# A change to a kernel

A Trainium2 kernel in raw Bass. Each change is traced through the code before it is run; then its result is given, and at the end why.

## The inputs

From the reference program:

~~~python
D_MODEL = 2048
BATCH = 1
SEQ = 512
DEPTH = 1
SB_HEADS = 8
SB_HEAD_DIM = 128
SB_WIDTH = SB_HEADS * SB_HEAD_DIM
SB_BLOCK = 128
HG_HEADS = 8
HG_KEY_DIM = 128
HG_VAL_DIM = 128
HG_K_WIDTH = HG_HEADS * HG_KEY_DIM
HG_V_WIDTH = HG_HEADS * HG_VAL_DIM
HG_CHUNK = 64
IN_COLS = 3 * SB_WIDTH + 2 * HG_K_WIDTH + 2 * HG_V_WIDTH + 2 * D_MODEL
D_FF = 5632
CONV_WIDTH = 3
EPS = 1e-6
kernel_name = "hybrid_stickbreaking_hgrn2_convffn"
_drawn_inputs = setup_inputs
def setup_inputs(seed: int = 0) -> dict:
    key = jax.random.key(seed)
    ks = jax.random.split(key, 16)
    f32 = jnp.float32
    nrm = lambda k, shape, s: jax.random.normal(k, shape, f32) * s
    return {
        "x": nrm(ks[0], (BATCH, SEQ, D_MODEL), 1.0),
        "g_mix": 1.0 + nrm(ks[1], (DEPTH, D_MODEL), 0.02),
        "w_in": nrm(ks[2], (DEPTH, D_MODEL, IN_COLS), D_MODEL ** -0.5),
        "g_q": 1.0 + nrm(ks[3], (DEPTH, SB_HEAD_DIM), 0.02),
        "g_k": 1.0 + nrm(ks[4], (DEPTH, SB_HEAD_DIM), 0.02),
        "lb_logits": nrm(ks[5], (DEPTH + 1, HG_K_WIDTH), 0.5),
        "g_hg_out": 1.0 + nrm(ks[6], (DEPTH, HG_VAL_DIM), 0.02),
        "p_a": nrm(ks[7], (DEPTH, SB_WIDTH, D_MODEL), SB_WIDTH ** -0.5),
        "p_b": nrm(ks[8], (DEPTH, HG_V_WIDTH, D_MODEL), HG_V_WIDTH ** -0.5),
        "w_o": nrm(ks[9], (DEPTH, D_MODEL, D_MODEL), D_MODEL ** -0.5),
        "g_ffn": 1.0 + nrm(ks[10], (DEPTH, D_MODEL), 0.02),
        "w_up": nrm(ks[11], (DEPTH, D_MODEL, 2 * D_FF), D_MODEL ** -0.5),
        "conv_w": nrm(ks[12], (DEPTH, CONV_WIDTH, 2 * D_FF), CONV_WIDTH ** -0.5),
        "conv_b": nrm(ks[13], (DEPTH, 2 * D_FF), 0.02),
        "w_down": nrm(ks[14], (DEPTH, D_FF, D_MODEL), D_FF ** -0.5),
    }
def setup_inputs(seed=0):
    import zlib
    import numpy as np
    out = dict(_drawn_inputs(seed))
    spreads = {}
    factors = {'g_mix': 4.102,
     'g_q': 28.393,
     'g_k': 26.674,
     'lb_logits': 2.908,
     'g_hg_out': 8.0,
     'g_ffn': 13.263,
     'conv_b': 13.085}
    for name, (base, spread) in spreads.items():
        noise = np.random.default_rng([zlib.crc32(name.encode()), seed]).standard_normal(out[name].shape)
        drawn = base * np.exp(spread * noise) if base else spread * noise
        out[name] = __import__('jax').numpy.asarray(drawn.astype(out[name].dtype))
    for name, factor in factors.items():
        out[name] = (out[name] * factor).astype(out[name].dtype)
    return out
~~~

## The kernel

This version passes the check below. Parts that the changes do not touch are left out, as marked.

~~~python
import numpy as np
import concourse.bass as bass
from concourse import mybir
F32 = mybir.dt.float32
F32R = mybir.dt.float32r
I32 = mybir.dt.int32
ALU = mybir.AluOpType
ACT = mybir.ActivationFunctionType
P = 128
SEQ = 512
DM = 2048
KT = DM // P
HEADS = 8
# ... lines 14 to 18 left out
UK = 8
UC = UK * P
WSLOTS = 4
# ... lines 22 to 34 left out
GATES = 2 * KT
GATE_TILES = 8
GATE_PAIRS = (GATES - GATE_TILES) // 2
PAIR_SLOTS = GATE_PAIRS * (KT // 2)
START_G = UNITS1
START_P = START_G + 2 * GATE_TILES
START2 = START_P + PAIR_SLOTS
RAWS, PLACES = 3, 3
START3 = START2 + UNITS2
START4 = START3 + UNITS3
HALF = SEQ // 2
KP = KT // 2
# ... lines 47 to 49 left out
WC = 7 * P
# ... lines 51 to 79 left out
NPRE, NGATE, BATCH = 24, PAIR_SLOTS // 2, 12
LANES = 3
# ... lines 82 to 86 left out
assert END == min(part[1] for t in TABLE[START_F[-1] + CYCLE:] for part in t[1])
assert [d for d, c in DOWNS] == list(range((len(GROUPS_F) - 1) * KT + 8))
S4, A12, A22, A11, S1, S3, S2 = range(7)
B21, B22, B11, T1, T3, T2, T4 = range(7)
PRODUCTS = [(A11, B11, 0, 0), (S2, T2, 0, 1), (A12, B21, 1, 0), (S4, B22, 1, 1),
            (A22, T4, 2, 0), (S1, T1, 2, 1), (S3, T3, 3, 0)]
DVE_STEPS4 = 7
# ... lines 94 to 99 stand in the diff
ROW = [0, 512, 896, 1152, 1280]
P_MIX, P_FFN, P_CONV = 0, KT, 2 * KT
P_LB0 = P_CONV + 2 * FT * 4
P_LB1 = P_LB0 + HEADS
P_GQ = P_LB1 + HEADS
P_GK, P_GH = P_GQ + 1, P_GQ + 2
# ... lines 106 to 117 left out
def build_program(nc, x_t, wstream, wgates, wslots, wfirst, params, out_t):
# ... lines 119 to 121 left out
    T = SEQ * 4
    def sb(name, cols, at, dt=F32):
        return nc.alloc_sbuf_tensor_at(name, [P, cols], dt, offset=base + at)
    w_raw = [sb(f"w_raw{j}", UC, 8 * UC * j) for j in range(WSLOTS)]
    w_lo = [sb(f"w_lo{j}", UC, 8 * UC * j, F32R) for j in range(WSLOTS)]
    w_hi = [sb(f"w_hi{j}", UC, 8 * UC * j + 4 * UC, F32R) for j in range(WSLOTS)]
    g_raw = [sb(f"g_raw{j}", WC, 4 * WC * j) for j in range(RAWS)]
    g_hi = [sb(f"g_hi{j}", WC, 4 * WC * (RAWS + 2 * j), F32R) for j in range(PLACES)]
    g_lo = [sb(f"g_lo{j}", WC, 4 * WC * (RAWS + 2 * j + 1), F32R) for j in range(PLACES)]
    assert 4 * WC * (RAWS + 2 * PLACES) <= 8 * WSLOTS * UC
    R1 = 12 * WSLOTS * UC
    R2 = R1 + 2 * KT * T
    R3 = R2 + KT * T
    R4 = R3 + KT * T
    u_hi = sb("u_hi", KT * SEQ, R1, F32R)
    u_lo = sb("u_lo", KT * SEQ, R1 + KT * T, F32R)
    m_hi = sb("m_hi", KT * SEQ, R1, F32R)
    m_raw = sb("m_raw", KT * SEQ, R1 + KT * T)
    m_lo = sb("m_lo", KT * SEQ, R1 + KT * T, F32R)
    x_in = sb("x_in", KT * SEQ, R2)
    y_raw = sb("y_raw", KT * SEQ, R2)
    y_lo = sb("y_lo", KT * SEQ, R2, F32R)
    x_sq = sb("x_sq", KT * SEQ, R3)
    y_hi = sb("y_hi", KT * SEQ, R3, F32R)
    NZ = ROW[4]
# ... lines 147 to 159 left out
    qn_hi, qn_lo = sb("qn_hi", SEQ, 32 * 1024, F32R), sb("qn_lo", SEQ, 32 * 1024 + T, F32R)
    kn_hi, kn_lo = (sb(n, 2 * P, 32 * 1024 + 2 * T + j * 8 * P, F32R) for j, n in enumerate(("kn_hi", "kn_lo")))
    assert 2 * T + 16 * P <= 8 * NP
    S = sb("S", NB * SEQ, at)
    cq = sb("cq", 6 * P, at + NB * T)
    kc = sb("kc", SEQ, at + NB * T + 4 * 6 * P)
    pre = sb("pre", SEQ, at + NB * T + 4 * 6 * P + T)
    suf = sb("suf", SEQ, at + NB * T + 4 * 6 * P + 2 * T)
    assert at + NB * T + 4 * 6 * P + 3 * T <= R4
    tile = [R4 + j * T for j in range(12)]
    qn, kn, v_in, v_tok = (sb(n, SEQ, tile[j]) for j, n in enumerate(("qn", "kn", "v_in", "v_tok")))
    sq, ms, rs, tmp, r_tok, og = (sb(n, SEQ, tile[4 + j]) for j, n in
                                  enumerate(("sq", "ms", "rs", "tmp", "r_tok", "og")))
    TOP = ROW[2]
    S_hi, S_lo = sb("S_hi", TOP, 40 * 1024, F32R), sb("S_lo", TOP, 40 * 1024 + 4 * TOP, F32R)
    v_hi2, v_lo2 = sb("v_hi2", 2 * P, 40 * 1024 + 8 * TOP, F32R), sb("v_lo2", 2 * P, tile[3], F32R)
    assert 8 * TOP + 8 * P <= 8 * 1024
    sq_lo = sb("sq_lo", SEQ, tile[4], F32R)
    sq_hi = sb("sq_hi", SEQ, 32 * 1024 + 8 * NP, F32R)
    t_at = [R3 + j * 4 * T for j in range(4)] + [32 * 1024, 40 * 1024, tile[0], tile[4]]
# ... lines 180 to 185 stand in the diff
    hb = [sb(f"hb{j}", SEQ, tile[10 + j]) for j in range(2)]
    c0 = R4 + 12 * T
    lmask = sb("lmask", 64 + len(SUB) * VC4, c0)
    c1 = c0 + 4 * (64 + len(SUB) * VC4)
    ident = sb("ident", P, c1)
    ntri_r = sb("ntri_r", P, c1 + 4 * P, F32R)
# ... lines 192 to 196 left out
    ring_at = [0, 7 * K, 14 * K, 21 * K, R1 + 46 * K, R1 + 53 * K]
    w4_two = [sb(f"w4_two{j}", 4 * WC, ring_at[2 * j]) for j in range(RING // 2)]
    w4_raw = [w4_two[j // 2][:, 2 * WC * (j % 2):2 * WC * (j % 2) + WC] for j in range(RING)]
    w4_lo = [sb(f"w4_lo{j}", WC, a, F32R) for j, a in enumerate(ring_at)]
    w4_hi = [sb(f"w4_hi{j}", WC, a + 4 * WC, F32R) for j, a in enumerate(ring_at)]
    VC = 7 * HALF
    kp_at = [R2 + 8 * VC * j for j in range(4)] + [32 * K, R1, R1 + 32 * K, R1 + 14 * K]
# ... lines 204 to 209 left out
    gu_sum, gv_sum, gg_sum = sb("gu_sum", HALF, c0), sb("gv_sum", HALF, c0 + T // 2), sb("gg_sum", SEQ, c0 + T)
# ... lines 211 to 240 left out
    banks = nc.alloc_psum_tensor("bank", [P, 8 * SEQ], F32)
    bank = [banks[:, j * SEQ:(j + 1) * SEQ] for j in range(8)]
# ... lines 243 to 248 left out
    w_hi_ready, w_ready = sem("w_hi_ready"), sem("w_ready")
    unit_done = sem("unit_done")
    tile_out = sem("tile_out")
# ... lines 252 to 260 left out
    sq_hi_ready, sq_ready, ssq_done, ms_ready, rs_ready = (
# ... lines 262 to 273 left out
    u_raw_ready, t_hi_ready, t_kp_ready = sem("u_raw_ready"), sem("t_hi_ready"), sem("t_kp_ready")
    gw_step, gw_sums, gate_step = sem("gw_step"), sem("gw_sums"), sem("gate_step")
    sums_step = [[sem(f"sums_step{j}_{lane}") for lane in range(LANES)] for j in range(4)]
    gate_stored = [sem(f"gate_stored{j}") for j in range(2)]
# ... lines 278 to 288 left out
    p1_ready, up_out, first_out, a_ready, dve4_step = (
        sem("p1_ready"), sem("up_out"), sem("first_out"), sem("a_ready"), sem("dve4_step"))
    early_done, low_copied, drained = sem("early_done"), sem("low_copied"), sem("drained")
# ... lines 292 to 331 left out
    def own_blocks(t):
        a = t[:, 4 * P:4 * P + 1]
        first = bass.AP(tensor=a.tensor, offset=a.offset, ap=[list(a.ap[0]), [3 * P, 2], [1, 2 * P]])
# ... lines 335 to 343 left out
    def halves(t, m, c=SEQ):
        return t[:, 0:c].rearrange("p (g two r) -> p g two r", two=2, r=m)
# ... lines 346 to 348 left out
        return Z[2 * (s % 2) + b // 2]
    def stage_mask(s, t):
        _, at_, width = KINDS[t - 1]
        return lmask[:, 64 + s * VC4 + at_:64 + s * VC4 + at_ + width]
    def sub_columns(s, t, half):
        m = SUB[s]
# ... lines 355 to 362 stand in the diff
        return t[:, j * P:(j + n) * P]
    def part(t, j, n=1):
        return t[:, j * HALF:(j + n) * HALF]
    def wide(f):
        return f >= WIDE
    def bank_halves(j0, j1, half):
        return banks[:, j0 * SEQ:j1 * SEQ].rearrange("p (b a c) -> p b a c", a=2, c=HALF)[:, :, half, :]
    def part_list(t, n):
        return t[:, 0:n * HALF].rearrange("p (b c) -> p b c", c=HALF)
    def down_bank(d):
        if d >= END:
            return bank[2 + d % GROUP]
        return bank[(7, 0, 1, 7)[d % GROUP] if wide(d // GROUP + 2) else GROUP + d % GROUP]
    with nc.Block() as block:
        @block.sync
        def _(sp_):
# ... lines 379 to 406 left out
            with sp_.Fori(1, START_P // WSLOTS) as r:
                for slot in range(WSLOTS):
                    sp_.wait_ge(unit_done, r * WSLOTS + (slot + 1))
# ... lines 410 to 412 left out
            for j in range(PAIR_SLOTS):
                raw = j % RAWS
                if j < RAWS:
                    sp_.wait_ge(unit_done, WSLOTS + START_P - (3, 3, 2)[j])
                else:
                    sp_.wait_ge(w_ready, START_P + j - RAWS + 1)
# ... lines 419 to 422 left out
            for slot in range(WSLOTS):
                if slot == 0:
                    sp_.wait_ge(w_ready, START2 - 1)
# ... lines 426 to 447 left out
            for e in range(d + 1 - STAGES, d + 1):
                _, done, value = stage_of(e)
# ... lines 450 to 461 left out
        def _(pool):
# ... lines 463 to 489 left out
            def first_sums(stage_, batch):
# ... lines 491 to 493 left out
                for n in range(batch * BATCH, (batch + 1) * BATCH):
                    done = sums_step[stage_][n % LANES]
# ... lines 496 to 550 left out
            for d, c in DOWNS[:-LAST]:
                buf, done, _ = stage_of(d)
                pool.wait_ge(down_out, GROUP + d + 1)
                pool.dma_start(out_t[:, c * SEQ:(c + 1) * SEQ], buf[:, :], accum_op=ALU.add).then_inc(done, 16)
                while seen < (d if d < END else d - END_STAGES + 2):
                    _, done, value = stage_of(seen)
# ... lines 557 to 559 left out
            for d in range(seen, len(DOWNS) - LAST):
                _, done, value = stage_of(d)
                pool.wait_ge(done, value)
        @block.scalar
        def _(act):
# ... lines 565 to 630 left out
            def head_steps(i, hh, p):
# ... lines 632 to 675 left out
                if p == 7 + 3 * late:
                    act.wait_ge(sp_ready, per(1, 1))
                    act.wait_ge(later_ready, per(1, 1))
                    act.activation(sp_hi[:, :], sp[:, :], ACT.Copy).then_inc(sp_hi_ready, 1)
# ... lines 680 to 692 left out
                if p == 11 + 2 * late:
                    act.wait_ge(mix_done, per(2, 1))
                    act.activation(cols(y_raw, per(1, 0)), misc_a[:, :], ACT.Copy).then_inc(act_step, 1)
                    steps.n += 1
                if p == 12 + late:
                    values(2)
                    act.wait_ge(prod_ready, per(2, 2))
                    act.activation(prod_hi[:, :], prod[:, :], ACT.Copy).then_inc(prod_hi_ready, 1)
# ... lines 701 to 704 left out
                if p == 16 + late:
# ... lines 706 to 708 left out
                    act.activation(S[:, 2 * SEQ + 3 * P:3 * SEQ], Z[3][:, 2 * P:3 * P],
                                   ACT.Copy).then_inc(cross_ready, 1)
# ... lines 711 to 734 left out
            for i in range(HEADS // HEADS_PER_BODY):
                phase1_body(i)
            def gate_hi(j):
                if j % 2 == 0:
                    act.wait_ge(g_raw_in[j % RAWS], 16 * (j // RAWS + 1))
                else:
                    act.wait_ge(gw_sums, j // 2 + 1)
                act.wait_ge(unit_done, WSLOTS + START_P + ((-1, 0, 0)[j] if j < PLACES else j - PLACES + 1))
# ... lines 743 to 751 stand in the diff
            YC = GROUP * SEQ
            def y_high(c):
                if c == 0:
                    steps.wait()
                if c == 2:
                    act.wait_ge(yb_ready, HEADS)
                act.wait_ge(unit_done, gate_unit(GATE_PAIRS - 2) + c + 1)
                act.activation(y_hi[:, c * YC:(c + 1) * YC], y_raw[:, c * YC:(c + 1) * YC],
                               ACT.Copy).then_inc(y_hi_ready, 1)
            for u in range(2 * GATE_TILES):
                if u + LEAD < 2 * GATE_TILES:
                    split_ahead(START_G, 0, 0, u)
                if u == 2 * GATE_TILES - 1:
                    gate_hi(0)
                if u == 0:
                    load_tables(EXP_LN_SET)
                head_steps(HEADS // HEADS_PER_BODY, -1, HEAD_UNITS + u)
# ... lines 769 to 776 stand in the diff
                    gate_hi(j + 2)
                else:
# ... lines 779 to 784 stand in the diff
                    y_high((j - (PAIR_SLOTS - KP)) // 2)
            gate_p1(GATE_PAIRS - 1)
            load_tables(SIGMOID_SET)
            with act.Fori(0, KT // 2) as i:
                for c in range(2):
                    for p in range(2):
# ... lines 791 to 794 left out
                        if p == 1:
                            act.wait_ge(m_raw_ready, i * 2 + (c + 1))
                            act.activation(cols(m_hi, i * 2 + c), cols(m_raw, i * 2 + c),
                                           ACT.Copy).then_inc(m_hi_ready, 1)
            def tile3(c):
                i = c // 2
                act.wait_ge(tile_out, 2 + TILES3 + c + 1)
# ... lines 802 to 807 left out
            def hi_kp(i):
                act.wait_ge(t_ready, KP + i + 1)
                act.activation(v_hi[i][:, 0:3 * HALF], v_raw[i % 3][:, 0:3 * HALF], ACT.Copy)
                act.activation(v_hi[i][:, 3 * HALF:VC], t_raw[:, :], ACT.Copy).then_inc(v_hi_ready, 1)
            def hi_slot(n):
                if exists(n):
# ... lines 814 to 819 left out
                    act.activation(w4_hi[ring][:, 0:width], w4_raw[ring][:, 0:width], ACT.Copy).then_inc(w4_hi_ready, 1)
# ... lines 821 to 829 left out
            act.wait_ge(unit_done, WSLOTS + START4 - 2)
# ... lines 831 to 836 left out
            def p1_copy(n, f):
# ... lines 838 to 841 left out
                elif f > 0:
                    act.wait_ge(up_out, 1)
                b0 = 4 * (f == 1)
                act.activation(g_sum[:, 0:HALF], bank[b0][:, 0:HALF], ACT.Copy).then_inc(p1_ready, 1)
            def low_halves(f, late):
                if late:
                    act.wait_ge(slot_done, START_F[f] + KP)
                    act.wait_ge(s_raw_ready, f)
# ... lines 850 to 856 stand in the diff
            def n_since(n, f):
                return n - (START_F[f] + KP)
            def conv_term(n, f, which):
                fn = f
                act.wait_ge(a_ready, fn * 2 + (which + 1))
                if f > 0:
                    act.wait_ge(s_raw_ready, fn)
                at_ = fn * 4 + (P_CONV + 4 * FT * which)
# ... lines 865 to 869 left out
            def s_high(n, f):
                act.wait_ge(s_raw_ready, (f + 1))
                act.activation(s_hi[f % 8][:, :], s_raw[f % 8][:, :], ACT.Copy).then_inc(s_hi_ready, 1)
            def take_down(n, d, slots_done):
# ... lines 874 to 878 left out
                act.activation(stage_of(d)[0][:, :], down_bank(d)[:, :], ACT.Copy).then_inc(down_out, 1)
            act.sem_inc(down_out, GROUP)
            def position(n):
# ... lines 882 to 894 left out
                if at_ == 1:
                    act.wait_ge(sumsq_ready, 2)
                    act.activation(h_sq_hi[:, :], og[:, :], ACT.Copy).then_inc(x_sq_ready, 1)
                if at_ == 2:
                    act.wait_ge(unit_done, WSLOTS + START4)
# ... lines 900 to 964 left out
        def _(dve):
# ... lines 966 to 1070 left out
            def stage4(s):
# ... lines 1072 to 1074 left out
                V = xl[:, at_ + SEQ:at_ + STAGE4].rearrange("p (b c) -> p b c", b=NB)
                one, two, three_ = (V[:, :, o:o + w].rearrange("p b (g i r) -> p b g i r", g=g, r=m)
# ... lines 1077 to 1299 left out
            def low_first():
                dve.wait_ge(sq_hi_ready, 3)
                dve.tensor_tensor(sq_lo[:, :], sq[:, :], sq_hi[:, :].bitcast(F32), ALU.subtract).then_inc(sq_ready, 1)
# ... lines 1303 to 1321 left out
            def gate_tile(t):
                j = t % 2
                if t > 1:
                    dve.wait_ge(gate_stored[j], 16 * (t // 2))
                dve.wait_ge(unit_done, WSLOTS + START_G + 2 * t + 2)
                dve.tensor_tensor(g_out[j][:, :], bank[t % 2][:, :], r_tok[:, :], ALU.mult).then_inc(tile_out, 1)
            def u_whole(kp):
                if kp == 0:
                    dve.wait_ge(mix_done, 2 * HEADS)
                if kp == 2:
                    dve.wait_ge(ssq_done, 3 * HEADS)
                at_ = 2 * kp * SEQ
                dve.tensor_tensor(u_raw[kp][:, :], u_hi[:, at_:at_ + 2 * SEQ].bitcast(F32),
                                  u_lo[:, at_:at_ + 2 * SEQ].bitcast(F32), ALU.add).then_inc(u_raw_ready, 1)
            def u_sums(kp):
                u = u_raw[kp]
                dve.wait_ge(u_raw_ready, kp + 1)
                dve.wait_ge(t_kp_ready, kp)
                dve.tensor_tensor(part(t_raw, 0), part(u, 1), part(u, 0), ALU.subtract).then_inc(t_step, 1)
                dve.tensor_tensor(part(t_raw, 1), part(u, 3), part(u, 1), ALU.subtract)
                dve.wait_ge(t_step, 2 * kp + 1)
                dve.tensor_tensor(part(t_raw, 2), part(u, 3), part(t_raw, 0), ALU.subtract).then_inc(t_step, 1)
                dve.wait_ge(t_step, 2 * kp + 2)
                dve.tensor_tensor(part(t_raw, 3), part(u, 2), part(t_raw, 2), ALU.subtract).then_inc(t_ready, 1)
            def low_sums(kp):
                dve.wait_ge(t_hi_ready, kp + 1)
                dve.tensor_tensor(t_lo[kp][:, :], t_raw[:, :], t_hi[kp][:, :].bitcast(F32),
                                  ALU.subtract).then_inc(t_kp_ready, 1)
            def gate_sums(j):
                w, u = g_raw[j % RAWS], j // 2
                dve.wait_ge(g_raw_in[j % RAWS], 16 * (j // RAWS + 1))
                dve.tensor_tensor(blocks(w, S1, 2).rearrange("p (a c) -> p a c", a=2),
                                  blocks(w, 0).unsqueeze(1).broadcast_to((P, 2, P)),
                                  blocks(w, A22, 2).rearrange("p (a c) -> p a c", a=2),
                                  ALU.add).then_inc(gw_step, 1)
                dve.wait_ge(gw_step, u * 2 + 1)
                dve.tensor_tensor(blocks(w, S2), blocks(w, S1), blocks(w, A11), ALU.add).then_inc(gw_step, 1)
                dve.wait_ge(gw_step, u * 2 + 2)
                dve.tensor_tensor(blocks(w, S4), blocks(w, A12), blocks(w, S2), ALU.add).then_inc(gw_sums, 1)
            def gate_lo(j):
                dve.wait_ge(w_hi_ready, START_P + j + 1)
# ... lines 1363 to 1392 stand in the diff
                dve.wait_ge(y_hi_ready, c + 1)
                dve.tensor_tensor(y_lo[:, c * YC:(c + 1) * YC], y_raw[:, c * YC:(c + 1) * YC],
                                  y_hi[:, c * YC:(c + 1) * YC].bitcast(F32), ALU.subtract).then_inc(y_ready, 1)
            for u in range(2 * GATE_TILES):
                if u in T_UNITS:
                    kp = T_UNITS.index(u)
# ... lines 1399 to 1404 left out
                if u + LEAD < 2 * GATE_TILES:
                    split_ahead(START_G, 0, 0, u)
                if u == 2 * GATE_TILES - 2:
                    gate_sums(1)
                if u == 2 * GATE_TILES - 1:
                    gate_lo(0)
                head_steps(HEADS // HEADS_PER_BODY, -1, HEAD_UNITS + u)
                if u > 0 and u % 2 == 0:
                    gate_tile(u // 2 - 1)
# ... lines 1414 to 1427 stand in the diff
                if j == 2:
                    u_sums(KP - 1)
                if j == 4:
                    low_sums(KP - 1)
                if j == PAIR_SLOTS - 3:
                    y_low(0)
                if j == PAIR_SLOTS - 2:
# ... lines 1435 to 1437 left out
            def two_branches(i):
                for c in range(2):
                    for p in range(2):
                        split_ahead(START2, i, 2 * 2, 2 * c + p)
                        if isinstance(i, int) and c == p == 0:
                            for q in range(5):
                                gate_pair(GATE_PAIRS - 1, q)
# ... lines 1445 to 1447 left out
                        dve.wait_ge(unit_done, i * 4 + (WSLOTS + START2 + 2 * c + p + 1))
                        dve.tensor_tensor((tmp, og)[p][:, :], bank[BANKS2[2 * c + p]][:, :], g,
                                          ALU.mult).then_inc(tile_out, 1)
                        if p == 1:
                            mr = cols(m_raw, i * 2 + c)
                            dve.wait_ge(tile_out, i * 4 + (2 + TILES2 + 2 * c + 2))
                            dve.tensor_tensor(mr, tmp[:, :], og[:, :], ALU.add).then_inc(m_raw_ready, 1)
                            dve.wait_ge(m_hi_ready, i * 2 + (c + 1))
                            dve.wait_ge(m_raw_ready, i * 2 + (c + 1))
                            dve.tensor_tensor(cols(m_lo, i * 2 + c), mr, cols(m_hi, i * 2 + c).bitcast(F32),
                                              ALU.subtract).then_inc(m_ready, 1)
# ... lines 1459 to 1464 left out
            def tile3(c):
                j, i = c % 2, c // 2
                done = START3 + 2 * c + 2 if i < KP - 1 else START4 - 1 + j
# ... lines 1468 to 1470 left out
                dve.wait_ge(unit_done, WSLOTS + done)
                dve.tensor_tensor(hb[j][:, :], bank[BANKS3[j]][:, :], xr[j][:, :], ALU.add).then_inc(tile_out, 1)
# ... lines 1473 to 1475 left out
            def t_sums(i):
# ... lines 1477 to 1480 left out
                dve.tensor_tensor(part(t_raw, 0), part(v, 3), part(v, 2), ALU.subtract).then_inc(t_step, 1)
                dve.tensor_tensor(part(t_raw, 1), part(v, 1), part(v, 3), ALU.subtract)
                dve.wait_ge(t_step, 2 * KP + 2 * i + 1)
                dve.tensor_tensor(part(t_raw, 2), part(v, 1), part(t_raw, 0), ALU.subtract).then_inc(t_step, 1)
                dve.wait_ge(t_step, 2 * KP + 2 * i + 2)
                dve.tensor_tensor(part(t_raw, 3), part(v, 0), part(t_raw, 2), ALU.subtract).then_inc(t_ready, 1)
# ... lines 1487 to 1492 left out
            def sums(n):
# ... lines 1494 to 1503 left out
                def two(j):
                    return w[:, :, j * P:(j + 1) * P]
# ... lines 1506 to 1509 left out
                dve.tensor_tensor(two_by_two(S1), two(0).unsqueeze(2).broadcast_to((P, m, 2, P)),
                                  two_by_two(A22), ALU.add).then_inc(w4_step, 1)
                dve.wait_ge(w4_step, u * 2 + 1)
                dve.tensor_tensor(two(S2), two(S1), two(A11), ALU.add).then_inc(w4_step, 1)
                dve.wait_ge(w4_step, u * 2 + 2)
                dve.tensor_tensor(two(S4), two(A12), two(S2), ALU.add).then_inc(w4_sums, 1)
            def lo_slot(n):
                if exists(n):
# ... lines 1518 to 1520 left out
                    dve.tensor_tensor(w4_lo[ring][:, 0:width], w4_raw[ring][:, 0:width],
                                      w4_hi[ring][:, 0:width].bitcast(F32), ALU.subtract).then_inc(w4_ready, 1)
# ... lines 1523 to 1542 left out
            def add_halves(f, late):
# ... lines 1544 to 1546 left out
                dve.tensor_tensor(part_list(sums, j1 - j0), bank_halves(j0, j1, 0), part_list(sums, j1 - j0),
                                  ALU.add).then_inc(drained, 1)
            def combine_wide(f):
                k, done = 2 * (f - WIDE), f * DVE_STEPS4
                dve.wait_ge(drained, k + 1)
                dve.tensor_tensor(part(early_sum, 1), part(early_sum, 1), part(early_sum, 0),
                                  ALU.subtract).then_inc(dve4_step, 1)
                dve.wait_ge(dve4_step, done + 1)
                dve.tensor_tensor(part(early_sum, 2), part(early_sum, 1), part(early_sum, 2),
                                  ALU.subtract).then_inc(dve4_step, 1)
                dve.wait_ge(drained, k + 2)
                dve.scalar_tensor_tensor(out=part(early_sum, 3), in0=part(late_sum, 1), scalar=-1.0,
                                         in1=part(early_sum, 1), op0=ALU.mult, op1=ALU.subtract).then_inc(dve4_step, 1)
            def take_up_wide(f):
                done = f * DVE_STEPS4
                dve.wait_ge(dve4_step, done + 2)
                dve.tensor_tensor(a_pad[1][:, PAD:PAD + SEQ].rearrange("p (a c) -> p a c", a=2),
                                  part(early_sum, 2).unsqueeze(1).broadcast_to((P, 2, HALF)),
                                  part_list(late_sum, 2), ALU.add).then_inc(dve4_step, 1)
                dve.wait_ge(dve4_step, done + 3)
                first_last = early_sum[:, :].rearrange("p (b c) -> p b c", c=HALF)[:, 0:4:3, :]
                dve.tensor_tensor(a_pad[0][:, PAD:PAD + SEQ].rearrange("p (a c) -> p a c", a=2),
                                  late_sum[:, 2 * HALF:4 * HALF].rearrange("p (a c) -> p a c", a=2),
                                  first_last, ALU.add).then_inc(up_out, 1)
            def combine(n, f):
                if wide(f):
                    add_halves(f, True)
                    combine_wide(f)
# ... lines 1575 to 1581 stand in the diff
                dve.tensor_tensor(v_sum[:, :], u_sum[:, :], bank[b0 + 3][:, 0:HALF],
                                  ALU.subtract).then_inc(dve4_step, 1)
                dve.scalar_tensor_tensor(out=g_sum[:, HALF:SEQ], in0=bank[b0 + 2][:, HALF:SEQ], scalar=-1.0,
                                         in1=u_sum[:, :], op0=ALU.mult, op1=ALU.subtract).then_inc(dve4_step, 1)
            def take_up(n, f):
                if wide(f):
                    take_up_wide(f)
                    return
                fn = f
                b0 = 4 * (f == 1)
                dve.wait_ge(dve4_step, fn * DVE_STEPS4 + 2)
                dve.tensor_tensor(a_pad[1][:, PAD:PAD + SEQ].rearrange("p (a c) -> p a c", a=2),
                                  v_sum[:, :].unsqueeze(1).broadcast_to((P, 2, HALF)),
                                  bank[b0 + 2][:, :].rearrange("p (a c) -> p a c", a=2), ALU.add).then_inc(dve4_step, 1)
                dve.wait_ge(dve4_step, fn * DVE_STEPS4 + 3)
                dve.tensor_tensor(a_pad[0][:, PAD:PAD + SEQ], bank[b0 + 1][:, :], g_sum[:, :],
                                  ALU.add).then_inc(first_out if f == 1 else up_out, 1)
            def normalise(n, f):
                fn = f
# ... lines 1601 to 1606 left out
                dve.wait_ge(dve4_step, fn * DVE_STEPS4 + 4)
                dve.tensor_tensor(a_pad[1][:, PAD:PAD + SEQ], a_pad[1][:, PAD:PAD + SEQ], r_tok4[:, :],
                                  ALU.mult).then_inc(a_ready, 1)
            def conv_tap(n, f, which, tap):
                fn = f
                y, at_ = (y_gate, y_val)[which], fn * 4 + (P_CONV + 4 * FT * which)
                if tap == 1:
                    dve.wait_ge(conv_start, fn * 2 + (which + 1))
                    dve.wait_ge(a_ready, fn * 2 + (which + 1))
                else:
                    dve.wait_ge(dve4_step, fn * DVE_STEPS4 + (5 + which))
# ... lines 1618 to 1625 left out
            def product(n, f):
                fn = f
                dve.wait_ge(silu_ready, fn + 1)
                dve.wait_ge(dve4_step, fn * DVE_STEPS4 + 7)
                dve.tensor_tensor(s_raw[f % 8][:, :], y_gate[:, :], y_val[:, :],
                                  ALU.mult).then_inc(s_raw_ready, 1)
            def s_low(n, f):
                k = f % 8
                dve.wait_ge(s_hi_ready, (f + 1))
                dve.tensor_tensor(s_lo[k][:, :], s_raw[k][:, :], s_hi[k][:, :].bitcast(F32),
                                  ALU.subtract).then_inc(s_ready, 1)
# ... lines 1637 to 1739 left out
        def _(pe):
# ... lines 1741 to 1757 left out
            def first_products(n, kk0, kk1):
                b, k0, first, last = n % 2, UK * (n // 2), n < 2, n >= 2
# ... lines 1760 to 1785 left out
            def mix(out):
                for b in range(2):
                    blk, row = slice(b * P, (b + 1) * P), slice(ROW[b], ROW[b + 1])
                    nc.tensor.matmul(out[:, b * P:SEQ], v_hi2[:, blk], S_hi[:, row], start=b == 0, stop=False,
                                     skip_group_check=True)
                    nc.tensor.matmul(out[:, b * P:SEQ], v_hi2[:, blk], S_lo[:, row], start=False, stop=False,
                                     skip_group_check=True)
                    nc.tensor.matmul(out[:, b * P:SEQ], v_lo2[:, blk], S_hi[:, row], start=False, stop=False,
                                     skip_group_check=True)
                for b in range(2, NB):
                    ins = nc.tensor.matmul(out[:, b * P:SEQ], v_tok[:, b * P:(b + 1) * P],
                                           S[:, b * SEQ + b * P:(b + 1) * SEQ], start=False, stop=b == NB - 1,
                                           skip_group_check=True)
# ... lines 1799 to 1812 left out
            def head_steps(i, hh, p):
# ... lines 1814 to 1825 left out
                if p == 6 + 3 * late:
# ... lines 1827 to 1836 left out
                    for b in range(rounded):
                        key, out = slice(b * P, (b + 1) * P), z_row(b)
                        nc.tensor.matmul(out, kn_hi[:, key], qn_hi[:, b * P:SEQ], start=b == 0, stop=False,
                                         skip_group_check=True)
                        nc.tensor.matmul(out, kn_hi[:, key], qn_lo[:, b * P:SEQ], start=False, stop=False,
                                         skip_group_check=True)
# ... lines 1843 to 1865 left out
                if p == 12 + late:
                    pe.wait_ge(tile_out, per(HEAD_TILES, 2 + 5 + 1))
# ... lines 1868 to 1896 left out
            def phase1_body(i):
                for hh in range(HEADS_PER_BODY):
                    late = i == hh == 0
                    for p in range(HEAD_UNITS):
                        t, half = divmod(p, 2)
                        if half == 0 and not (late and t in (2, 3)):
                            pe.wait_ge(tile_out, i * (HEADS_PER_BODY * HEAD_TILES) + (hh * HEAD_TILES + t + 1))
# ... lines 1904 to 1911 left out
                        elif not (late and p == 1):
                            unit(i * BODY1 + (hh * HEAD_UNITS + p), (hh * HEAD_UNITS + p) % WSLOTS,
                                 t if late and t < 4 else (hh * HEAD_TILES + t) % 2,
                                 u_hi, u_lo, UK * half, half == 0, half == 1,
# ... lines 1916 to 1920 left out
            for i in range(HEADS // HEADS_PER_BODY):
                phase1_body(i)
            for u in range(2 * GATE_TILES):
                t, half = divmod(u, 2)
                if half == 0:
                    pe.wait_ge(tile_out, TILES_G + t + 1)
                unit(START_G + u, u % WSLOTS, t % 2, u_hi, u_lo, UK * half, half == 0, half == 1)
                head_steps(HEADS // HEADS_PER_BODY, -1, HEAD_UNITS + u)
# ... lines 1929 to 1946 stand in the diff
                    else:
                        at_ = {B21: odd, B22: odd + HALF, B11: even}[x]
                        xh, xl_ = u_hi[:, at_:at_ + HALF], u_lo[:, at_:at_ + HALF]
                    nc.tensor.matmul(out, wh, xh, start=kp == 0 and half == 0, stop=False, skip_group_check=True)
# ... lines 1951 to 1958 stand in the diff
            with pe.Fori(1, KT // 2) as i:
                for p in range(4):
                    pe.wait_ge(tile_out, i * 4 + (TILES2 + p - 1))
                    unit(i * 4 + (START2 + p), p, BANKS2[p], y_hi, y_lo, UK * (p % 2), True, True)
            def unit3(i, p, c, half):
                if half == 0:
                    pe.wait_ge(tile_out, i * 2 + (TILES3 + c + 1))
# ... lines 1966 to 1972 left out
            def bank_free(f, j):
                d = GROUP * (f - 3)
                if f == WIDE:
# ... lines 1976 to 1978 left out
                pe.wait_ge(drained, 2 * (f - WIDE) - (j < EARLY))
# ... lines 1980 to 1992 left out
            def wide_products(at_, f, kp, ring):
# ... lines 1994 to 1999 left out
                else:
# ... lines 2001 to 2003 left out
                    for j in range(7):
                        ins = wide_high(f, kp, ring, j)
                        if kp == KP - 1 and j == EARLY - 1:
                            ins.then_inc(early_done, 1)
                return ins
            def down_free(d):
# ... lines 2010 to 2014 left out
                elif d >= END:
                    pe.wait_ge(drained, 2 * (FT - WIDE))
# ... lines 2017 to 2020 left out
                else:
                    pe.wait_ge(drained, 2 * (f - WIDE) + 1)
# ... lines 2023 to 2162 left out
~~~

## The check

Each version is built for the chip and then run in the instruction-level simulator with its race detector on. The run must end, and the outputs must be finite and agree with the reference within bounds. A version can fail by a data race, a semaphore race, a deadlock, NaN or inf, wrong values, a read of memory that it has not written, or a refusal by the build. The simulator fills memory that was never written with NaN and refuses most reads of bytes that still belong to an earlier tile.

## Change 1, to the kernel above

~~~diff
--- before.py
+++ after.py
@@ -94,6 +94,9 @@
 WIDE = 7
 WIDE_PRODUCTS = [(A11, B11), (S2, T2), (S3, T3), (A22, T4), (S1, T1), (A12, B21), (S4, B22)]
 EARLY = 3
+WIDE_PAIRS = GATE_PAIRS - 1
+SPLIT = 4
+GATE_STEPS = 7
 TILES_G = HEADS * HEAD_TILES
 TILES2 = TILES_G + GATES
 TILES3 = TILES2 + 2 * KT
@@ -180,6 +183,9 @@
     t_hi = [sb(f"t_hi{j}", 2 * SEQ, a, F32R) for j, a in enumerate(t_at)]
     u_raw = [sb(f"u_raw{j}", 2 * SEQ, a) for j, a in enumerate(t_at)]
     t_lo = [sb(f"t_lo{j}", 2 * SEQ, a + 2 * T, F32R) for j, a in enumerate(t_at)]
+    t_both = [sb(f"t_both{j}", 4 * SEQ, a, F32R) for j, a in enumerate(t_at)]
+    u_both = sb("u_both", 2 * KT * SEQ, R1, F32R)
+    g_parts = sb("g_parts", 2 * KT * SEQ, R1)
     g_out = [sb(f"g_out{j}", SEQ, tile[10 + j]) for j in range(2)]
     g_in = [sb(f"g_in{j}", 2 * SEQ, tile[2 * j]) for j in range(2)]
     xr = [sb(f"xr{j}", SEQ, tile[j]) for j in range(2)]
@@ -355,8 +361,17 @@
         a = S[:, 0:1]
         return bass.AP(tensor=a.tensor, offset=a.offset + 2 * half * (SEQ + P) + t * m,
                        ap=[list(a.ap[0]), [SEQ + P, 2], [4 * m, P // (4 * m)], [1, (4 - t) * m]])
-    def gate_bank(k):
-        return 4 * ((k + 1) % 2)
+    def gate_banks(k):
+        first = 2 - k if k < WIDE_PAIRS else 1 - k
+        return [(first + j) % 8 for j in range(7)]
+    def gate_copies(k):
+        return 7 * min(k, WIDE_PAIRS) + max(k - WIDE_PAIRS, 0)
+    def gate_high(j, n=1):
+        v = g_parts[:, 0:KT * SEQ].rearrange("p (j c) -> p j c", c=2 * SEQ)[:, j:j + n, HALF:SEQ]
+        return v if n > 1 else g_parts[:, 2 * j * SEQ + HALF:2 * j * SEQ + SEQ]
+    def gate_low(j, n=1):
+        v = g_parts[:, KT * SEQ:2 * KT * SEQ].rearrange("p (j c) -> p j c", c=2 * SEQ)[:, j:j + n, HALF:SEQ]
+        return v if n > 1 else g_parts[:, KT * SEQ + 2 * j * SEQ + HALF:KT * SEQ + 2 * j * SEQ + SEQ]
     def gate_unit(k):
         return WSLOTS + START_P + KP * (k + 1)
     def blocks(t, j, n=1):
@@ -743,9 +758,16 @@
                 act.activation(g_hi[j % PLACES][:, :], g_raw[j % RAWS][:, :], ACT.Copy).then_inc(w_hi_ready, 1)
             def gate_p1(k):
                 act.wait_ge(unit_done, gate_unit(k))
-                if k > 0:
-                    act.wait_ge(tile_out, 2 + TILES_G + GATE_TILES + 2 * k)
-                act.activation(gg_sum[:, 0:HALF], bank[gate_bank(k)][:, 0:HALF], ACT.Copy).then_inc(p1_ready, 1)
+                act.activation(gg_sum[:, 0:HALF], bank[gate_banks(k)[0]][:, 0:HALF], ACT.Copy).then_inc(p1_ready, 1)
+            def gate_copy(k):
+                act.wait_ge(gate_step, GATE_STEPS * k)
+                for c, b in enumerate(gate_banks(k)):
+                    if c < 6:
+                        act.wait_ge(early_done, 6 * k + c + 1)
+                    else:
+                        act.wait_ge(unit_done, gate_unit(k))
+                    act.activation(g_parts.rearrange("p (a x) -> p a x", a=2)[:, :, 2 * c * SEQ + HALF:2 * c * SEQ + SEQ],
+                                   bank[b].rearrange("p (a c) -> p a c", a=2), ACT.Copy).then_inc(p1_ready, 1)
             def high_sums(kp):
                 act.wait_ge(t_ready, kp + 1)
                 act.activation(t_hi[kp][:, :], t_raw[:, :], ACT.Copy).then_inc(t_hi_ready, 1)
@@ -769,8 +791,6 @@
                 if u in T_UNITS:
                     high_sums(T_UNITS.index(u))
             for j in range(PAIR_SLOTS):
-                if j > 0 and j % KP == 0:
-                    gate_p1(j // KP - 1)
                 if j == 0:
                     gate_hi(1)
                 if j + 2 < PAIR_SLOTS:
@@ -779,6 +799,8 @@
                     if j + 2 == PAIR_SLOTS:
                         act.wait_ge(w_ready, START2)
                     split_ahead(START_P, 0, 0, j)
+                if j % KP == KP - 1 and j // KP < WIDE_PAIRS:
+                    gate_copy(j // KP)
                 if j == 3:
                     high_sums(KP - 1)
                 if j > PAIR_SLOTS - KP and j % 2 == 1:
@@ -850,7 +872,7 @@
                     act.activation(part_list(late_sum, 4), bank_halves(EARLY, 7, 1),
                                    ACT.Copy).then_inc(low_copied, 1)
                 else:
-                    act.wait_ge(early_done, f - WIDE + 1)
+                    act.wait_ge(early_done, 6 * WIDE_PAIRS + f - WIDE + 1)
                     act.wait_ge(up_out, f - 1)
                     act.activation(part_list(early_sum, EARLY), bank_halves(0, EARLY, 1),
                                    ACT.Copy).then_inc(low_copied, 1)
@@ -1363,30 +1385,62 @@
                 dve.tensor_tensor(g_lo[j % PLACES][:, :], g_raw[j % RAWS][:, :],
                                   g_hi[j % PLACES][:, :].bitcast(F32), ALU.subtract).then_inc(w_ready, 1)
             def gate_pair(k, q):
-                b0, done = gate_bank(k), 5 * k
+                b, done = gate_banks(k), GATE_STEPS * k
                 stores = 16 * ((GATE_TILES + 2 * k) // 2)
                 if q == 0:
-                    dve.wait_ge(p1_ready, k + 1)
-                    dve.tensor_tensor(gu_sum[:, :], bank[b0][:, HALF:SEQ], gg_sum[:, 0:HALF],
+                    dve.wait_ge(p1_ready, gate_copies(k) + 1)
+                    dve.tensor_tensor(gu_sum[:, :], bank[b[0]][:, HALF:SEQ], gg_sum[:, 0:HALF],
                                       ALU.subtract).then_inc(gate_step, 1)
                     dve.wait_ge(gate_step, done + 1)
-                    dve.tensor_tensor(gv_sum[:, :], gu_sum[:, :], bank[b0 + 3][:, 0:HALF],
+                    dve.tensor_tensor(gv_sum[:, :], gu_sum[:, :], bank[b[3]][:, 0:HALF],
                                       ALU.subtract).then_inc(gate_step, 1)
-                    dve.scalar_tensor_tensor(out=gg_sum[:, HALF:SEQ], in0=bank[b0 + 2][:, HALF:SEQ], scalar=-1.0,
+                    dve.scalar_tensor_tensor(out=gg_sum[:, HALF:SEQ], in0=bank[b[2]][:, HALF:SEQ], scalar=-1.0,
                                              in1=gu_sum[:, :], op0=ALU.mult, op1=ALU.subtract).then_inc(gate_step, 1)
                 if q == 1:
                     dve.wait_ge(gate_stored[1], stores)
                     dve.wait_ge(gate_step, done + 2)
                     dve.tensor_tensor(g_out[1][:, :].rearrange("p (a c) -> p a c", a=2),
                                       gv_sum[:, :].unsqueeze(1).broadcast_to((P, 2, HALF)),
-                                      bank[b0 + 2][:, :].rearrange("p (a c) -> p a c", a=2), ALU.add).then_inc(gate_step, 1)
+                                      bank[b[2]][:, :].rearrange("p (a c) -> p a c", a=2), ALU.add).then_inc(gate_step, 1)
                 if q == 2:
                     dve.wait_ge(gate_stored[0], stores)
                     dve.wait_ge(gate_step, done + 3)
-                    dve.tensor_tensor(g_out[0][:, :], bank[b0 + 1][:, :], gg_sum[:, :], ALU.add).then_inc(gate_step, 1)
+                    dve.tensor_tensor(g_out[0][:, :], bank[b[1]][:, :], gg_sum[:, :], ALU.add).then_inc(gate_step, 1)
                 if q > 2:
                     dve.wait_ge(gate_step, done + (5, 4)[q - 3])
                     dve.tensor_tensor(g_out[q - 3][:, :], g_out[q - 3][:, :], r_tok[:, :],
+                                      ALU.mult).then_inc(tile_out, 1)
+            def wide_early(k):
+                dve.wait_ge(p1_ready, gate_copies(k) + EARLY)
+                dve.tensor_tensor(gate_high(0, EARLY), gate_high(0, EARLY), gate_low(0, EARLY),
+                                  ALU.add).then_inc(gate_step, 1)
+            def wide_late(k):
+                done = GATE_STEPS * k
+                dve.wait_ge(p1_ready, gate_copies(k) + 7)
+                dve.tensor_tensor(gate_high(EARLY, 7 - EARLY), gate_high(EARLY, 7 - EARLY), gate_low(EARLY, 7 - EARLY),
+                                  ALU.add).then_inc(gate_step, 1)
+                dve.wait_ge(gate_step, done + 1)
+                dve.tensor_tensor(gate_low(0), gate_high(1), gate_high(0), ALU.subtract).then_inc(gate_step, 1)
+            def wide_pair(k, q):
+                done, stores = GATE_STEPS * k, 16 * ((GATE_TILES + 2 * k) // 2)
+                two = lambda t: t.rearrange("p (a c) -> p a c", a=2)
+                if q == 1:
+                    dve.wait_ge(gate_step, done + 3)
+                    dve.tensor_tensor(gate_low(1), gate_low(0), gate_high(2), ALU.subtract).then_inc(gate_step, 1)
+                    dve.scalar_tensor_tensor(out=gate_high(1), in0=gate_high(4), scalar=-1.0, in1=gate_low(0),
+                                             op0=ALU.mult, op1=ALU.subtract).then_inc(gate_step, 1)
+                    dve.wait_ge(gate_stored[1], stores)
+                    dve.wait_ge(gate_step, done + 4)
+                    dve.tensor_tensor(two(g_out[1][:, :]), gate_low(1).unsqueeze(1).broadcast_to((P, 2, HALF)),
+                                      gate_high(3, 2), ALU.add).then_inc(gate_step, 1)
+                if q == 2:
+                    dve.wait_ge(gate_stored[0], stores)
+                    dve.wait_ge(gate_step, done + 5)
+                    dve.tensor_tensor(two(g_out[0][:, :]), gate_high(5, 2), gate_high(0, 2),
+                                      ALU.add).then_inc(gate_step, 1)
+                if q > 1:
+                    dve.wait_ge(gate_step, done + (7, 6)[q - 2])
+                    dve.tensor_tensor(g_out[q - 2][:, :], g_out[q - 2][:, :], r_tok[:, :],
                                       ALU.mult).then_inc(tile_out, 1)
             YC = GROUP * SEQ
             def y_low(c):
@@ -1414,14 +1468,19 @@
             for j in range(PAIR_SLOTS):
                 if j == 0:
                     gate_lo(1)
+                k, q = j // KP - 1, j % KP
+                if k >= 0 and q == 0:
+                    wide_early(k)
+                    gate_sums(j + 3)
+                    wide_late(k)
                 if j + 2 < PAIR_SLOTS:
                     gate_lo(j + 2)
                 else:
                     split_lo(START_P + j + 2, (j + 2) % WSLOTS)
-                if j + 3 < PAIR_SLOTS and j % 2 == 0:
+                if j + 3 < PAIR_SLOTS and j % 2 == 0 and not (k >= 0 and q == 0):
                     gate_sums(j + 3)
-                if j >= KP and j % KP < 5:
-                    gate_pair(j // KP - 1, j % KP)
+                if k >= 0 and 0 < q < 4:
+                    wide_pair(k, q)
                 if j == 0:
                     gate_tile(GATE_TILES - 1)
                     u_whole(KP - 1)
@@ -1575,7 +1634,7 @@
                     return
                 fn = f
                 b0 = 4 * (f == 1)
-                dve.wait_ge(p1_ready, GATE_PAIRS + fn + 1)
+                dve.wait_ge(p1_ready, gate_copies(GATE_PAIRS) + fn + 1)
                 dve.tensor_tensor(u_sum[:, :], bank[b0][:, HALF:SEQ], g_sum[:, 0:HALF],
                                   ALU.subtract).then_inc(dve4_step, 1)
                 dve.wait_ge(dve4_step, fn * DVE_STEPS4 + 1)
@@ -1929,18 +1988,13 @@
             def gate_slot(j):
                 k, kp = divmod(j, KP)
                 n = START_P + j
-                b0 = gate_bank(k)
-                if kp == 0:
-                    if k == 0:
-                        pe.wait_ge(ms_ready, 3 * HEADS)
-                    else:
-                        pe.wait_ge(tile_out, 2 + TILES_G + GATE_TILES + 2 * (k - 1))
-                if k == 0:
-                    pe.wait_ge(t_kp_ready, kp + 1)
+                b = gate_banks(k)
                 pe.wait_ge(w_ready, n + 1)
                 even, odd = 2 * kp * SEQ, (2 * kp + 1) * SEQ
-                for w, x, b, half in PRODUCTS:
-                    out = bank[b0 + b][:, half * HALF:(half + 1) * HALF]
+                for w, x, i, half in PRODUCTS:
+                    if kp == 0 and half == 0:
+                        pe.wait_ge(p1_ready, gate_copies(k - 1) + i)
+                    out = bank[b[i]][:, half * HALF:(half + 1) * HALF]
                     wh, wl = (blocks(t[j % PLACES], w) for t in (g_hi, g_lo))
                     if x >= T1:
                         xh, xl_ = part(t_hi[kp], x - T1), part(t_lo[kp], x - T1)
@@ -1951,8 +2005,69 @@
                     nc.tensor.matmul(out, wh, xl_, start=False, stop=False, skip_group_check=True)
                     ins = nc.tensor.matmul(out, wl, xh, start=False, stop=kp == KP - 1, skip_group_check=True)
                 ins.then_inc(unit_done, 1)
+            def gate_moving(kp, x):
+                if x >= T1:
+                    t, at_ = t_both[kp], (x - T1) * HALF
+                else:
+                    t, at_ = u_both, {B21: (2 * kp + 1) * SEQ, B22: (2 * kp + 1) * SEQ + HALF, B11: 2 * kp * SEQ}[x]
+                return t.rearrange("p (a c) -> p a c", a=2)[:, :, at_:at_ + HALF]
+            def gate_highs(j, i0, i1):
+                k, kp = divmod(j, KP)
+                for i in range(i0, i1):
+                    w, x = WIDE_PRODUCTS[i]
+                    if kp == 0 and k == 0 and i == 6:
+                        pe.wait_ge(tile_out, 2 + TILES_G + GATE_TILES - 1)
+                    if kp == 0 and k == 1 and i == 0:
+                        pe.wait_ge(tile_out, 2 + TILES_G + GATE_TILES)
+                    if kp == 0 and k > 0:
+                        pe.wait_ge(p1_ready, gate_copies(k - 1) + i)
+                    ins = nc.tensor.matmul(bank[gate_banks(k)[i]].rearrange("p (a c) -> p a c", a=2),
+                                           blocks(g_hi[j % PLACES], w), gate_moving(kp, x), start=kp == 0,
+                                           stop=kp == KP - 1, skip_group_check=True)
+                    if kp == KP - 1 and i < 6:
+                        ins.then_inc(early_done, 1)
+                return ins
+            def gate_lows(j, i0, i1):
+                k, kp = divmod(j, KP)
+                for i in range(i0, i1):
+                    w, x = WIDE_PRODUCTS[i]
+                    ins = nc.tensor.matmul(bank[gate_banks(k)[i]][:, 0:HALF], blocks(g_lo[j % PLACES], w),
+                                           gate_moving(kp, x)[:, 0, :], start=False, stop=False, skip_group_check=True)
+                return ins
+            def gate_wide(j):
+                k, kp = divmod(j, KP)
+                n = START_P + j
+                if j == 0:
+                    pe.wait_ge(ms_ready, 3 * HEADS)
+                if k == 0:
+                    pe.wait_ge(t_kp_ready, kp + 1)
+                pe.wait_ge(w_hi_ready, n + 1)
+                if kp == 0:
+                    gate_highs(j, 0, SPLIT)
+                    pe.wait_ge(w_ready, n + 1)
+                    gate_lows(j, 0, SPLIT)
+                    gate_highs(j, SPLIT, 7)
+                    ins = gate_lows(j, SPLIT, 7)
+                elif kp == KP - 1:
+                    pe.wait_ge(w_ready, n + 1)
+                    gate_lows(j, 0, EARLY)
+                    gate_highs(j, 0, EARLY)
+                    gate_lows(j, EARLY, 7)
+                    ins = gate_highs(j, EARLY, 7)
+                elif kp % 2 == 0:
+                    gate_highs(j, 0, 7)
+                    pe.wait_ge(w_ready, n + 1)
+                    ins = gate_lows(j, 0, 7)
+                else:
+                    pe.wait_ge(w_ready, n + 1)
+                    gate_lows(j, 0, 7)
+                    ins = gate_highs(j, 0, 7)
+                return ins
             for j in range(PAIR_SLOTS):
-                gate_slot(j)
+                if j // KP < WIDE_PAIRS:
+                    gate_wide(j).then_inc(unit_done, 1)
+                else:
+                    gate_slot(j)
             pe.wait_ge(tile_out, 2 + TILES2 - 2)
             for p in range(4):
                 unit(START2 + p, p, BANKS2[p], y_hi, y_lo, UK * (p % 2), True, True, y_ready, GROUP)
~~~

### Trace

1. The hunks, in order.
- Constants: `WIDE_PAIRS`, `SPLIT`, `GATE_STEPS`.
- SBUF views: `t_both`, `u_both`, `g_parts`, over existing bytes.
- Helpers: `gate_banks` replaces `gate_bank`; `gate_copies`, `gate_high` and `gate_low` are new.
- ACT: `gate_p1` loses its `tile_out` wait; `gate_copy` is new (reads seven banks, increments `p1_ready`); the slot loop calls it. The `early_done` wait in the late phase gets an offset of 6 * WIDE_PAIRS.
- DVE: `gate_pair` uses new banks and step base; `wide_early`, `wide_late`, `wide_pair` are new; the loop order changes; the `p1_ready` base in `combine` changes.
- PE: `gate_slot` has new waits and banks; `gate_wide` and its helpers serve pairs 0 to 10.

2. Constants. KT = 16, so GATES = 32, GATE_PAIRS = (32 - 8) // 2 = 12, KP = 8, PAIR_SLOTS = 96 and WIDE_PAIRS = 11. Pairs 0 to 10 are wide (slots 0 to 87); pair 11 is slots 88 to 95. `gate_copies(10)` = 70, `gate_copies(11)` = 77, `gate_copies(12)` = 78.

3. Does `g_parts` overwrite operands still in use? It covers R1, where `u_hi` and `u_lo` sit. `gate_high(j)` takes columns 1024j + 256 to 1024j + 511, the second half of an even tile, and `gate_low` the same in the low area. `gate_moving` reads 2·kp·SEQ for B11 (first half only), and the odd tile for B21 and B22. `u_whole` does read the second half. The first copy, c = 0 of pair 0, waits for `early_done` 1, set in slot 7. PE reached slot 7 only after `t_kp_ready` 8, which follows `low_sums(7)`. Both sources are therefore consumed; this closes.

4. The copy's shape. `g_parts.rearrange(... a=2)[:, :, 2*c*SEQ+HALF:...]` gives [P, 2, 256], matching a bank seen as [P, 2, 256]. The bank's first half is wh·xh plus wl·xh and its second half wh·xl, so adding the two is the full product. A moving operand of 2 × 256 = 512 columns fits one bank.

5. Accumulation flags. At kp = 0 the highs run with `start=True` over the whole bank, then the lows add with `start=False` to the first half. Slot 7 issues lows first, all accumulating. The last write to bank i < 6 is its high in slot 7, which carries `early_done`; bank 6 is covered by `unit_done`. The Trainium skill's PSUM page says matmuls land in issue order, so these increments cover the earlier lows too.

6. Step counts on DVE. Per wide pair: early 1, late 2, q == 1 three, q == 2 one, total 7 = GATE_STEPS. Pair 0: `wide_late` waits for 1, q = 1 for 3 and 4, q = 2 for 5, then 7 and 6 for the scalings. The value `gate_high(1)` is rewritten in q = 1 after `gate_low(0)` was formed. The outer output uses `gate_high(0, 2)`, entries 0 and 1, which are the A11·B11 sum and that rewritten value. ACT's next copy waits for `GATE_STEPS * k`. This is consistent.

7. Possible deadlock at a boundary. ACT at j = 7 issues `gate_hi(9)` before `gate_copy(0)`; DVE supplied sums for slot 9 at j = 6. PE slot 8 needs `w_ready` for slot 8, issued by DVE at j = 6, and copies from ACT, which need only slot 7. `gate_sums(11)` at DVE j = 8 follows only `wide_early`, which needs three copies. No cycle appears in the printed lines.

8. Bank handover between wide pairs. `gate_banks(k)[i]` = (2 - k + i) % 8. Pair 0: 2,3,4,5,6,7,0. Pair 1: 1 to 7. Pair 2: 0 to 6. Bank i of pair k was bank c = i - 1 of pair k - 1, free once `p1_ready` reaches gate_copies(k-1) + i, exactly what `gate_highs` waits for. For i = 0 the last user was c = 6 of pair k - 2, free at gate_copies(k-1). For pair 0, bank 0 waits for gate tile 6 (`GATE_TILES - 1`), and pair 1 waits for tile 7 before bank 1. Banks 2 and 3 against the last head depend on left-out lines beside `ms_ready`.

9. Handover from wide to narrow, k = 11. `first = 1 - k` = -10, so the banks begin 6, 7, 0, 1. Pair 10 has first = -8, banks 0 to 6. Bank 6 is thus pair 10's c = 6, whose copy brings `p1_ready` to 77. Bank 7 belongs to pair 9's c = 6 (70), bank 0 to c = 0 (71), bank 1 to c = 1 (72). `gate_slot` waits `p1_ready, gate_copies(k - 1) + i`, giving 70, 71, 72, 73. Banks 7, 0 and 1 are covered. Bank 6 is allowed at 70, which was reached once pair 9 was copied.

10. Does another wait cover bank 6? Slot 88 first waits for `w_ready` START_P + 89. DVE issues `gate_lo(88)` at j = 86 and ACT `gate_hi(88)` at j = 86, the latter needing only slot 85 done. ACT's `gate_copy(10)` comes after, at j = 87. Its c = 6 read waits for `unit_done` `gate_unit(10)`, the end of slot 87. PE then goes straight to slot 88: `start=True` into bank 6, columns 0 to 255. The removed `tile_out` wait, which used to protect the start of a pair, has no substitute for this bank. ACT's read of all of bank 6 and PE's write both follow the end of slot 87 with nothing between them. The Trainium skill's PSUM page states that TensorE writing and ScalarE reading one bank and quadrant together is a collision.

11. Remaining bases. `gate_pair(11)` waits 78 and has 77 as its step base, consistent; `combine` starts at 78 + fn + 1; the late `early_done` base is 66 = 6 × 11. After the gates, PE waits for tile_out 2 + TILES2 - 2 before using `BANKS2`, whose value is left out, so overlap with 6 or 7 is undecided.

12. Weighing. Operand reuse, steps and wide-pair banks close. The unordered pair in step 10 exists on every schedule: PE's first product of pair 11 against ACT's seventh copy of pair 10 in bank 6. Wrong numbers could follow, but the race detector should report the unordered access first.

Verdict before the run: it fails with a data race (chance of passing: 5 in 100).

### Result

The version read memory that it had not written, or went out of bounds.

~~~text
RuntimeError: Attempt to read data for sbuf tensor u_both_145 (id: 102) accessed memory that's potentially conflicting with
  - u_hi_70 (line 127, 
~~~

## Trying a fix

The message, cut after "line 127,", says a read through `u_both_145` met bytes held by `u_hi_70`. Slot 0's first high product, (A11, B11), reads `u_both`; only `u_hi` and `u_lo`, separate allocations on those bytes, were written. The change's `u_both` line set it off. `t_both` over `t_hi`, `t_lo` repeats the slip. Step 3 checked lifetimes, not ownership. Writers and readers need one allocation, so the narrow names become slices, as `w4_raw` is of `w4_two`. Step 10's fault is separate: bank 6 needs count 77, pair 11 waits for 70. Returning pair 11 to its old banks 0 to 3, pair 10's copies c = 0 to 3, needs 71 to 74, and likely keeps it clear of `BANKS2`.

~~~diff
--- before.py
+++ after.py
@@ -137,6 +137,7 @@
     R3 = R2 + KT * T
     R4 = R3 + KT * T
-    u_hi = sb("u_hi", KT * SEQ, R1, F32R)
-    u_lo = sb("u_lo", KT * SEQ, R1 + KT * T, F32R)
+    u_both = sb("u_both", 2 * KT * SEQ, R1, F32R)
+    u_hi = u_both[:, 0:KT * SEQ]
+    u_lo = u_both[:, KT * SEQ:2 * KT * SEQ]
     m_hi = sb("m_hi", KT * SEQ, R1, F32R)
     m_raw = sb("m_raw", KT * SEQ, R1 + KT * T)
@@ -181,9 +182,8 @@
     sq_hi = sb("sq_hi", SEQ, 32 * 1024 + 8 * NP, F32R)
     t_at = [R3 + j * 4 * T for j in range(4)] + [32 * 1024, 40 * 1024, tile[0], tile[4]]
-    t_hi = [sb(f"t_hi{j}", 2 * SEQ, a, F32R) for j, a in enumerate(t_at)]
+    t_both = [sb(f"t_both{j}", 4 * SEQ, a, F32R) for j, a in enumerate(t_at)]
     u_raw = [sb(f"u_raw{j}", 2 * SEQ, a) for j, a in enumerate(t_at)]
-    t_lo = [sb(f"t_lo{j}", 2 * SEQ, a + 2 * T, F32R) for j, a in enumerate(t_at)]
-    t_both = [sb(f"t_both{j}", 4 * SEQ, a, F32R) for j, a in enumerate(t_at)]
-    u_both = sb("u_both", 2 * KT * SEQ, R1, F32R)
+    t_hi = [t[:, 0:2 * SEQ] for t in t_both]
+    t_lo = [t[:, 2 * SEQ:4 * SEQ] for t in t_both]
     g_parts = sb("g_parts", 2 * KT * SEQ, R1)
     g_out = [sb(f"g_out{j}", SEQ, tile[10 + j]) for j in range(2)]
@@ -363,5 +363,5 @@
                        ap=[list(a.ap[0]), [SEQ + P, 2], [4 * m, P // (4 * m)], [1, (4 - t) * m]])
     def gate_banks(k):
-        first = 2 - k if k < WIDE_PAIRS else 1 - k
+        first = 2 - k if k < WIDE_PAIRS else 0
         return [(first + j) % 8 for j in range(7)]
     def gate_copies(k):
@@ -1994,5 +1994,5 @@
                 for w, x, i, half in PRODUCTS:
                     if kp == 0 and half == 0:
-                        pe.wait_ge(p1_ready, gate_copies(k - 1) + i)
+                        pe.wait_ge(p1_ready, gate_copies(k - 1) + i + 1)
                     out = bank[b[i]][:, half * HALF:(half + 1) * HALF]
                     wh, wl = (blocks(t[j % PLACES], w) for t in (g_hi, g_lo))
~~~

Each wide operand is now read through the allocation that its halves were written through, at unchanged addresses. Pair 11 starts bank i only after pair 10's copy i, and the `tile_out` wait before `START2` follows all seven copies. Risks remain: `g_parts` still takes interleaved bytes inside `u_both`, left-out users must accept slices, and banks 2 and 3 at pair 0 rest on unprinted lines beside `ms_ready`. No space is added. A pass is more likely than not. Chance of passing: 69 in 100.

The patched version passed the check.

The run confirms that one allocation per wide operand satisfies the check; bytes and addresses stay as they were, and the patched version was not run on a chip. The bank change removes the overlap of step 10, which no run tested alone. It gives up the rotation for pair 11: bank 0 waits for 71, where bank 7 was free at 70. That banks 0 to 3 avoid `BANKS2` was a guess at left-out lines.

## Why change 1 failed

By the check's text, most reads of bytes that still belong to an earlier tile are refused, so here the bytes must be read through the allocation that they were written through. The passing kernel did so with `u_hi[:, at_:at_ + HALF]`. The code puts the same F32R bytes at the same addresses, so a chip would read the intended data: only the checker objects to this fault. For the second, in this kernel PE may rewrite a bank only after the other engine's last read of it is counted. The removed `tile_out` wait ensured that in the passing kernel, where a pair reused the banks of the pair two before it.

The trace in hindsight. Step 3 left a question out; what it says of lifetimes holds. It set `g_parts` against the columns that `gate_moving` reads and asked only whether the new copies overwrite operands too early. It did not ask under which name those bytes had been written; step 4 then checked shapes and sums, not names. Step 1 had itself listed the views as lying over existing bytes. Searching the diff for a write to `u_both` or `t_both` finds none, while the first product of slot 0 reads `u_both`, 88 slots before the place the forecast chose.

The second fault, in steps 9 and 10, holds on recount, though the run stopped before that point and the race was not run. The patched version lacks it: pair 11 takes banks 0 to 3, free at 71, 72, 73 and 74, and waits for those counts. The Trainium skill's PSUM page calls such an overlap as that in bank 6 a collision on a chip. Step 12 is false where it expects the race detector to report first: the read of `u_both` comes earlier, and the run ended with a refused read, not with a data race.

To carry over. When a change adds a second allocation over live bytes, look for a write under the new name to the bytes that it reads, before its first read; this simulator refuses most such reads even where the bytes are right.
